# A change to a kernel

A Trainium2 kernel in Tile. Each change is traced through the code before it is run; then its result is given, and at the end why.

## The inputs

From the reference program:

~~~python
D_MODEL = 2048
BATCH = 1
SEQ = 256
DEPTH = 1
ATTN_HEADS = 8
HEAD_DIM = 128
ATTN_WIDTH = ATTN_HEADS * HEAD_DIM
CONV_WIDTH = D_MODEL // 2
CONV_K = 3
MOBA_BLOCK = 256
MOBA_TOP_K = 3
QUERY_CHUNK = 64
D_FF = 4 * D_MODEL
PLE_DIM = 256
RMS_EPS = 1e-6
IN_SIZES = (ATTN_WIDTH, ATTN_WIDTH, ATTN_WIDTH, CONV_WIDTH, CONV_WIDTH, CONV_WIDTH, D_MODEL, D_MODEL)
IN_COLS = sum(IN_SIZES)
kernel_name = 'hybrid_moba_shortconv_block'
_drawn_inputs = setup_inputs
def setup_inputs(seed: int = 0) -> dict:
    key = jax.random.key(seed)
    ks = jax.random.split(key, 16)
    f32 = jnp.float32
    def nrm(k, shape, scale):
        return jax.random.normal(k, shape, f32) * scale
    def gain(k, shape):
        return 1.0 + 0.05 * jax.random.normal(k, shape, f32)
    return {
        'x': nrm(ks[0], (BATCH, SEQ, D_MODEL), 1.0),
        'p': nrm(ks[1], (DEPTH, BATCH, SEQ, PLE_DIM), 1.0),
        'g_mix': gain(ks[2], (DEPTH, D_MODEL)),
        'w_in': nrm(ks[3], (DEPTH, D_MODEL, IN_COLS), D_MODEL ** -0.5),
        'g_q': gain(ks[4], (DEPTH, HEAD_DIM)),
        'g_k': gain(ks[5], (DEPTH, HEAD_DIM)),
        'w_conv': nrm(ks[6], (DEPTH, CONV_K, CONV_WIDTH), CONV_K ** -0.5),
        'w_attn_out': nrm(ks[7], (DEPTH, ATTN_WIDTH, D_MODEL), ATTN_WIDTH ** -0.5),
        'w_conv_out': nrm(ks[8], (DEPTH, CONV_WIDTH, D_MODEL), CONV_WIDTH ** -0.5),
        'w_o': nrm(ks[9], (DEPTH, D_MODEL, D_MODEL), D_MODEL ** -0.5),
        'g_mlp': gain(ks[10], (DEPTH, D_MODEL)),
        'w_up': nrm(ks[11], (DEPTH, D_MODEL, D_FF), D_MODEL ** -0.5),
        'w_down': nrm(ks[12], (DEPTH, D_FF, D_MODEL), D_FF ** -0.5),
        'g_ple': gain(ks[13], (DEPTH, D_MODEL)),
        'w_ple_gate': nrm(ks[14], (DEPTH, D_MODEL, D_MODEL), D_MODEL ** -0.5),
        'w_ple_proj': nrm(ks[15], (DEPTH, PLE_DIM, D_MODEL), PLE_DIM ** -0.5),
    }
def setup_inputs(seed=0):
    import zlib
    import numpy as np
    out = dict(_drawn_inputs(seed))
    spreads = {}
    factors = {'g_q': 8.0, 'g_k': 8.0, 'g_ple': 23.076}
    for name, (base, spread) in spreads.items():
        noise = np.random.default_rng([zlib.crc32(name.encode()), seed]).standard_normal(out[name].shape)
        drawn = base * np.exp(spread * noise) if base else spread * noise
        out[name] = __import__('jax').numpy.asarray(drawn.astype(out[name].dtype))
    for name, factor in factors.items():
        out[name] = (out[name] * factor).astype(out[name].dtype)
    return out
~~~

## The kernel

This version passes the check below.

~~~python
from contextlib import ExitStack
import concourse.bass as bass
import concourse.tile as tile
from concourse import mybir
from concourse.masks import make_causal_mask, make_identity
from concourse._compat import with_exitstack
F32 = mybir.dt.float32
F32R = mybir.dt.float32r
AF = mybir.ActivationFunctionType
ALU = mybir.AluOpType
AX = mybir.AxisListType
PSUM = bass.MemoryType.PSUM
N_BIG = 10
N_SLOT = 52
P = 128
S = 256
D = 2048
NT = S // P
HEADS = 8
HD = 128
CW = 512
KU = 4
UNIT = 2048
HALF = UNIT // 2
EPS = 1e-6
SCALE = HD ** -0.5
MASKED = -3.0e38
G_MIX, G_MLP, G_PLE, G_Q, G_K, W_CONV = 0, 16, 32, 48, 49, 50
N_VEC = W_CONV + 24
@with_exitstack
def hybrid_block_kernel(ctx: ExitStack, tc: tile.TileContext, ins: dict, out: bass.AP):
    nc = tc.nc
    const = ctx.enter_context(tc.tile_pool(name="const", bufs=1))
    wp = ctx.enter_context(tc.tile_pool(name="wp", bufs=N_BIG))
    bp = ctx.enter_context(tc.tile_pool(name="bp", bufs=N_SLOT))
    sm = ctx.enter_context(tc.tile_pool(name="sm", bufs=2))
    pp = ctx.enter_context(tc.tile_pool(name="pp", bufs=1, space=PSUM))
    def big(shape, dtype, name):
        return wp.tile(shape, dtype, tag="big", name=name)
    def slot(shape, dtype, name):
        return bp.tile(shape, dtype, tag="slot", name=name)
    banks = {"acc": [0, 1, 2, 3, 4, 5], "tr": [6, 7]}
    def psum(kind, shape, name):
        i = banks[kind].pop(0)
        banks[kind].append(i)
        return pp.tile(shape, F32, tag=f"b{i}", name=name)
    def bank(name):
        return psum("acc", [P, CW], name)
    vec = const.tile([P, N_VEC], F32, name="vec")
    nc.scalar.dma_start(vec, ins["vec"])
    half = const.tile([P, 8], F32, name="half")
    nc.vector.memset(half, -0.5)
    warm = const.tile([P, 8], F32, name="warm")
    nc.scalar.activation(warm, half, AF.Copy)
    ident = const.tile([P, P], F32, name="ident")
    make_identity(nc, ident)
    ones = const.tile([P, P], F32, name="ones")
    nc.gpsimd.memset(ones, 1.0)
    mask = const.tile([P, 3, P], F32, name="mask")
    make_causal_mask(nc, mask[:, 0, :], MASKED)
    nc.gpsimd.memset(mask[:, 1, :], 0.0)
    make_causal_mask(nc, mask[:, 2, :], MASKED)
    def col(i):
        return vec[:, i:i + 1]
    def rsqrt_mean(dst, sumsq, n, k):
        nc.vector.tensor_scalar(dst, sumsq, 1.0 / n, EPS, op0=ALU.mult, op1=ALU.add)
        nc.gpsimd.tensor_tensor(dst, dst, half[:, :k], op=ALU.pow)
    def split(hi, lo, src, gain=None):
        if gain is None:
            nc.scalar.activation(hi, src, AF.Copy)
            nc.vector.tensor_sub(lo, src, hi.bitcast(F32))
        else:
            nc.scalar.activation(hi, src, AF.Copy, scale=gain)
            nc.vector.scalar_tensor_tensor(lo, src, gain, hi.bitcast(F32), op0=ALU.mult, op1=ALU.subtract)
    def xsplit(xs, k, src, gain=None):
        x = slot([P, 2, S], F32R, "x")
        split(x[:, 0, :], x[:, 1, :], src, gain)
        xs[k] = x
    pending = []
    def run_pending(n):
        for _ in range(min(n, len(pending))):
            pending.pop(0)()
    def parts(name="w"):
        w = big([P, 2, HALF], F32R, name)
        return w[:, 0, :], w[:, 1, :]
    def split_half(raw, step=HALF, between=None):
        hi, lo = parts()
        for i in range(0, HALF, step):
            if between:
                between(i // step)
            split(hi[:, i:i + step], lo[:, i:i + step], raw[:, i:i + step])
        return hi, lo
    def load_unit(w):
        raw = big([P, UNIT], F32, "raw")
        nc.sync.dma_start(raw, w)
        return [split_half(raw[:, h * HALF:(h + 1) * HALF]) for h in range(2)]
    def load_half(w):
        raw = big([P, HALF], F32, "raw")
        nc.sync.dma_start(raw, w)
        return split_half(raw)
    def load_rows(w):
        raw = big([P, UNIT], F32, "raw")
        nc.sync.dma_start(raw.rearrange("p (n f) -> p n f", n=4), w.rearrange("n p f -> p n f"))
        src = raw.rearrange("p (n k m) -> p k n m", n=4, k=KU)
        halves = []
        for h in range(2):
            hi, lo = parts()
            view = [t.rearrange("p (k n m) -> p k n m", n=4, k=2) for t in (hi, lo)]
            split(view[0], view[1], src[:, 2 * h:2 * h + 2])
            halves.append((hi, lo))
        return halves
    def rows(units, xs, name, pops=1):
        nu = len(units)
        ps = [bank(f"ps_{name}_{t}") for t in range(NT)]
        for u, load in enumerate(units):
            wt = load()
            for j in range(KU):
                k = KU * u + j
                hi, lo = (p[:, (j % 2) * CW:(j % 2 + 1) * CW] for p in wt[j // 2])
                for t in range(NT):
                    xh, xl = (xs[k][:, i, t * P:(t + 1) * P] for i in range(2))
                    nc.tensor.matmul(ps[t], xh, hi, start=k == 0, stop=False)
                    nc.tensor.matmul(ps[t], xh, lo, start=False, stop=False)
                    nc.tensor.matmul(ps[t], xl, hi, start=False, stop=k == KU * nu - 1)
            run_pending(pops)
        return ps
    def qkv(c, load=load_unit):
        return [lambda u=u: load(ins["w_qkv"][c, u]) for u in range(4)]
    def tiles(wname, n, us=range(4)):
        w = ins[wname]
        return [lambda u=u: load_rows(w[n:n + 4, :, u * CW:(u + 1) * CW]) for u in us]
    def tile_of(wt, part, i):
        return wt[i // 8][part][:, (i % 8) * P:(i % 8 + 1) * P]
    def cols(wt, xs, name, at=0, nk=16, flush=None):
        ps = bank(f"ps_{name}")
        def high(k):
            nc.tensor.matmul(ps, tile_of(wt, 0, at + k), xs[k].rearrange("p a s -> p (a s)"), start=k == 0, stop=k == nk - 1)
        for k in range(nk - 1):
            if k == flush:
                run_pending(len(pending))
            high(k)
        for k in range(nk):
            nc.tensor.matmul(ps[:, S:], tile_of(wt, 1, at + k), xs[k][:, 0, :], start=False, stop=False)
        high(nk - 1)
        return ps
    def total(dst, ps):
        nc.scalar.activation(dst, ps[:, S:], AF.Copy)
        nc.vector.tensor_add(dst, ps[:, :S], dst)
    def temp(name):
        return sm.tile([P, S], F32, tag="temp", name=name, bufs=8)
    def square_sum(ss, i, src):
        if i == 0:
            nc.scalar.activation(ss, src, AF.Square)
        else:
            sq = sm.tile([P, 2, S], F32, tag="sq", name="sq", bufs=1)
            nc.scalar.activation(sq, src, AF.Square)
            nc.vector.tensor_add(ss, ss, sq)
    def rstd_columns(ss, name):
        ps = psum("tr", [P, NT], f"ps_ss_{name}")
        for t in range(NT):
            for i in range(2):
                nc.tensor.matmul(ps[:, t:t + 1], ss[:, i, t * P:(t + 1) * P], ones[:, 0:1], start=i == 0, stop=i == 1)
        rstd = const.tile([P, NT], F32, name=f"rstd_{name}")
        rsqrt_mean(rstd, ps, D, NT)
        return rstd
    def rstd_rows(rstd, name):
        diag = slot([P, NT, P], F32, f"diag_{name}")
        for t in range(NT):
            nc.vector.tensor_scalar_mul(diag[:, t, :], ident, rstd[:, t:t + 1])
        ps = psum("tr", [P, S], f"ps_rstd_{name}")
        nc.tensor.matmul(ps, ones, diag.rearrange("p t s -> p (t s)"), start=True, stop=True)
        row = const.tile([P, S], F32, name=f"rstd_row_{name}")
        nc.scalar.activation(row, ps, AF.Copy)
        return row
    xT, st0, xraw = {}, {}, {}
    ss0 = slot([P, 2, S], F32, "ss0")
    def load_first(w):
        raw = big([P, UNIT], F32, "raw")
        at = len(xraw)
        for i in range(KU):
            nc.sync.dma_start(raw[:, i * CW:(i + 1) * CW], w[:, i * CW:(i + 1) * CW])
            if i % 2 == 0:
                u = at + i // 2
                xraw[u] = slot([P, 2, S], F32, f"x_{u}")
                src = ins["xT"][u].rearrange("p (k s) -> p k s", s=S)
                if u == 0:
                    for k in range(2):
                        nc.sync.dma_start(xraw[u][:, k, :], src[:, k, :])
                else:
                    nc.sync.dma_start(xraw[u], src)
        def split_x(k):
            xsplit(xT, k, xraw[k // 2][:, k % 2, :], col(G_MIX + k))
        return [split_half(raw[:, h * HALF:(h + 1) * HALF], CW, lambda i: split_x(2 * (at + h) + i)) for h in range(2)]
    def x_stats():
        for u in range(8):
            pending.append(lambda u=u: square_sum(ss0, u, xraw[u]))
        pending.append(lambda: st0.update(col=rstd_columns(ss0, "mix")))
        pending.append(lambda: st0.update(row=rstd_rows(st0["col"], "mix")))
    qs, ks, vs = {}, {}, {}
    def tokens(ps, name):
        parts = []
        for t in range(NT):
            raw = slot([P, CW], F32, f"{name}_{t}")
            nc.scalar.activation(raw, ps[t], AF.Copy, scale=st0["col"][:, t:t + 1])
            parts.append(raw)
        return parts
    def qk_evac(ps, name):
        parts = tokens(ps, name)
        ssq = sm.tile([P, NT, 4], F32, tag="ssqh", name=f"ssq_{name}")
        for t in range(NT):
            junk = sm.tile([P, HD], F32, tag="junk", name="junk", bufs=1)
            for h in range(4):
                nc.scalar.activation(junk, parts[t][:, h * HD:(h + 1) * HD], AF.Square, accum_out=ssq[:, t, h:h + 1])
        rinv = sm.tile([P, NT, 4, 1], F32, tag="rinvh", name=f"rinv_{name}")
        rsqrt_mean(rinv.rearrange("p t h o -> p (t h o)"), ssq.rearrange("p t h -> p (t h)"), HD, NT * 4)
        for t in range(NT):
            heads = parts[t].rearrange("p (h d) -> p h d", d=HD)
            nc.vector.tensor_mul(heads, heads, rinv[:, t].to_broadcast([P, 4, HD]))
        return parts
    attnT = {}
    def head(h):
        c, o = h // 4, (h % 4) * HD
        st = {}
        def qk_transpose():
            ps = psum("tr", [P, 2, S], f"tr_qk_{h}")
            for i, src in enumerate((qs[c], ks[c])):
                for t in range(NT):
                    nc.tensor.transpose(ps[:, i, t * P:(t + 1) * P], src[t][:, o:o + HD], ident)
            qk = slot([P, 2, S], F32, f"qkT_{h}")
            for i, g in enumerate((G_Q, G_K)):
                nc.scalar.activation(qk[:, i, :], ps[:, i, :], AF.Copy, scale=col(g))
            st["qk"] = qk
        def scores():
            qk = st["qk"]
            ps = psum("tr", [P, 3, P], f"ps_s_{h}")
            nc.tensor.matmul(ps[:, 0, :], qk[:, 0, :P], qk[:, 1, :P], start=True, stop=True)
            nc.tensor.matmul(ps[:, 1:3, :], qk[:, 0, P:], qk[:, 1, :], start=True, stop=True)
            s = slot([P, 3, P], F32, f"s_{h}")
            nc.vector.scalar_tensor_tensor(s, ps, SCALE, mask, op0=ALU.mult, op1=ALU.add)
            nmax = sm.tile([P, NT], F32, tag="nmax", name=f"nmax_{h}")
            den = sm.tile([P, NT], F32, tag="den", name=f"den_{h}")
            for t, part in enumerate((s[:, 0, :], s[:, 1:3, :].rearrange("p a b -> p (a b)"))):
                nc.vector.tensor_reduce(nmax[:, t:t + 1], part, axis=AX.X, op=ALU.max, negate=True)
                nc.scalar.activation(part, part, AF.Exp, bias=nmax[:, t:t + 1], accum_out=den[:, t:t + 1])
            nc.vector.reciprocal(den, den)
            nc.vector.tensor_scalar_mul(s[:, 0, :], s[:, 0, :], den[:, 0:1])
            nc.vector.tensor_scalar_mul(s[:, 1:3, :], s[:, 1:3, :], den[:, 1:2])
            st["p"] = s
        def p_transpose():
            ps = psum("tr", [P, 3, P], f"tr_p_{h}")
            for i in range(3):
                nc.tensor.transpose(ps[:, i, :], st["p"][:, i, :], ident)
            pT = slot([P, 3, P], F32, f"pT_{h}")
            nc.scalar.activation(pT, ps, AF.Copy)
            st["pT"] = pT
        def values():
            pT = st["pT"]
            ps = psum("tr", [P, S], f"ps_o_{h}")
            nc.tensor.matmul(ps, vs[c][0][:, o:o + HD], pT[:, 0:2, :], start=True, stop=False)
            nc.tensor.matmul(ps[:, P:], vs[c][1][:, o:o + HD], pT[:, 2, :], start=False, stop=True)
            xsplit(attnT, h, ps)
        pending.extend((qk_transpose, scores, p_transpose, values))
    for c in range(2):
        if c == 0:
            ps_q = rows(qkv(0, load_first), xT, "q0")
            x_stats()
            ps_k = rows(qkv(2), xT, "k0", pops=3)
            qs[c], ks[c] = qk_evac(ps_q, "q0"), qk_evac(ps_k, "k0")
        else:
            qs[c] = qk_evac(rows(qkv(1), xT, "q1"), "q1")
            ks[c] = qk_evac(rows(qkv(3), xT, "k1"), "k1")
        vs[c] = tokens(rows(qkv(4 + c), xT, f"v{c}"), f"v{c}")
        for h in range(4 * c, 4 * c + 4):
            head(h)
    w_in = ins["w_in"]
    row0 = st0["row"]
    convT = {}
    for j in range(8):
        cc, cx, cb = temp("cc"), temp("cx"), temp("cb")
        for i, dst in ((1, cc), (2, cx), (0, cb)):
            total(dst, cols(load_unit(w_in[8 * i + j]), xT, f"conv{i}_{j}"))
            nc.vector.tensor_mul(dst, dst, row0)
            run_pending(1)
        u = sm.tile([P, S + 2], F32, tag="u", name=f"u_{j}")
        nc.gpsimd.memset(u[:, 0:2], 0.0)
        nc.vector.tensor_mul(u[:, 2:], cc, cx)
        y = temp("y")
        nc.scalar.activation(y, u[:, 2:], AF.Copy, scale=col(W_CONV + 16 + j))
        nc.vector.scalar_tensor_tensor(y, u[:, 1:S + 1], col(W_CONV + 8 + j), y, op0=ALU.mult, op1=ALU.add)
        nc.vector.scalar_tensor_tensor(y, u[:, 0:S], col(W_CONV + j), y, op0=ALU.mult, op1=ALU.add)
        nc.vector.tensor_mul(y, y, cb)
        xsplit(convT, j, y)
    def transposed(n, src, done):
        ps = psum("tr", [P, 2, S], f"tr_{n}")
        for i in range(2):
            o = (n + i) % 4 * P
            for t in range(NT):
                nc.tensor.transpose(ps[:, i, t * P:(t + 1) * P], src[t][:, o:o + P], ident)
        done(n, ps)
    mT = {}
    def split_m(n, ps):
        for i in range(2):
            xsplit(mT, n + i, ps[:, i, :])
    for c in range(4):
        gates = []
        for i in range(2):
            ps = rows(tiles("w_in", 24 + 16 * i + 4 * c), xT, f"g{i}_{c}", pops=2)
            g = [slot([P, CW], F32, f"g{i}_{c}_{t}") for t in range(NT)]
            for t in range(NT):
                nc.scalar.activation(g[t], ps[t], AF.Sigmoid, scale=st0["col"][:, t:t + 1])
            gates.append(g)
        run_pending(len(pending))
        for i, xs in enumerate((attnT, convT)):
            ps = rows(tiles("w_branch", 4 * c, range(2 * i, 2 * i + 2)), xs, f"y{i}_{c}")
            for t in range(NT):
                nc.vector.tensor_mul(gates[i][t], ps[t], gates[i][t])
        for t in range(NT):
            nc.vector.tensor_add(gates[0][t], gates[0][t], gates[1][t])
        for n in (4 * c, 4 * c + 2):
            pending.append(lambda n=n, m=gates[0]: transposed(n, m, split_m))
    r = {}
    def add_to_r(n, ps):
        dst = r[n // 2][:, n % 2, :]
        for i in range(2):
            nc.vector.tensor_add(dst, ps[:, i * S:(i + 1) * S], dst)
    for u in range(8):
        r[u] = slot([P, 2, S], F32, f"r_{u}")
        nc.sync.dma_start(r[u], ins["xT"][u].rearrange("p (k s) -> p k s", s=S))
    hT = {}
    ss1 = slot([P, 2, S], F32, "ss1")
    for n in range(16):
        add_to_r(n, cols(load_unit(ins["w_o"][n]), mT, f"o_{n}", flush=12))
        xsplit(hT, n, r[n // 2][:, n % 2, :], col(G_MLP + n))
        if n % 2 == 1:
            square_sum(ss1, n // 2, r[n // 2])
    hP = {}
    row1 = None
    ss2 = slot([P, 2, S], F32, "ss2")
    d = {}
    def end_r(n, ps):
        u = n // 2
        nc.vector.tensor_add(r[u], ps, r[u])
        for i in range(2):
            xsplit(hP, n + i, r[u][:, i, :], col(G_PLE + n + i))
        square_sum(ss2, u, r[u])
    for q in range(4):
        uT = {}
        ready = []
        for n in range(16):
            ready.append(cols(load_unit(ins["w_up"][16 * q + n]), hT, f"up_{q}_{n}"))
            if q == 0 and n == 0:
                rstd1 = rstd_columns(ss1, "mlp")
                continue
            if q == 0 and n == 1:
                row1 = rstd_rows(rstd1, "mlp")
            for ps in ready:
                a = temp("a")
                total(a, ps)
                nc.vector.scalar_tensor_tensor(a, a, 0.0, row1, op0=ALU.max, op1=ALU.mult)
                nc.scalar.activation(a, a, AF.Square)
                xsplit(uT, len(uT), a)
            ready = []
        for c in range(4):
            ps = rows(tiles("w_down", 16 * q + 4 * c), uT, f"dn_{q}_{c}")
            for t in range(NT):
                if q == 0:
                    d[c, t] = slot([P, CW], F32, f"d_{c}_{t}")
                    nc.scalar.activation(d[c, t], ps[t], AF.Copy)
                else:
                    nc.vector.tensor_add(d[c, t], ps[t], d[c, t])
            if q == 3:
                for n in (4 * c, 4 * c + 2):
                    pending.append(lambda n=n, m=(d[c, 0], d[c, 1]): transposed(n, m, end_r))
    praw = slot([P, 2, S], F32, "p")
    nc.sync.dma_start(praw, ins["pT"].rearrange("p (k s) -> p k s", s=S))
    pT = {}
    for k in range(2):
        xsplit(pT, k, praw[:, k, :])
    def finish(n, gate, proj):
        y = temp(f"o_{n}")
        total(y, gate)
        nc.vector.tensor_mul(y, y, row2)
        nc.scalar.activation(y, y, AF.Sigmoid)
        if n < 15:
            z = temp(f"proj_{n}")
            total(z, proj)
        else:
            z = proj[:, :S]
        nc.vector.tensor_mul(y, z, y)
        nc.vector.tensor_add(y, y, r[n // 2][:, n % 2, :])
        nc.sync.dma_start(out[n * P:(n + 1) * P, :], y)
    ready = []
    for n in range(16):
        wt = load_unit(ins["w_ple_gate"][n])
        if n % 4 == 0:
            wproj = load_half(ins["w_ple_proj"][n // 4])
        gate = cols(wt, hP, f"pg_{n}", flush=12)
        if n < 15:
            proj = cols([wproj], pT, f"proj_{n}", at=2 * (n % 4), nk=2)
        else:
            proj = bank("ps_proj_15")
            for k in range(2):
                wh, wl = (p[:, (6 + k) * P:(7 + k) * P] for p in wproj)
                xh, xl = (pT[k][:, i, :] for i in range(2))
                nc.tensor.matmul(proj[:, :S], wh, xh, start=k == 0, stop=False)
                nc.tensor.matmul(proj[:, :S], wh, xl, start=False, stop=False)
                nc.tensor.matmul(proj[:, :S], wl, xh, start=False, stop=k == 1)
        ready.append((n, gate, proj))
        if n == 0:
            rstd2 = rstd_columns(ss2, "ple")
            continue
        if n == 1:
            row2 = rstd_rows(rstd2, "ple")
        for args in ready:
            finish(*args)
        ready = []
def _chunks(w):
    import numpy as _np
    k, n = w.shape
    w = w.reshape(k // (KU * P), KU, P, n // CW, CW).transpose(3, 0, 2, 1, 4)
    return _np.ascontiguousarray(w).reshape(n // CW, k // (KU * P), P, UNIT)
def _tiles(w):
    import numpy as _np
    k, n = w.shape
    w = w.reshape(k // D, 16, P, n // P, P).transpose(0, 3, 2, 1, 4)
    return _np.ascontiguousarray(w).reshape(-1, P, UNIT)
def kernel(**inputs):
    import numpy as _np
    import concourse.bacc as _bacc
    from concourse.bass_utils import run_bass_kernel_spmd as _run
    a = {k: _np.asarray(v) for k, v in inputs.items()}
    def pairs(v):
        t = v.T.reshape(-1, 2, P, S).transpose(0, 2, 1, 3)
        return _np.ascontiguousarray(t).reshape(-1, P, 2 * S)
    lay = {"xT": pairs(a["x"][0]), "pT": pairs(a["p"][0, 0])[0]}
    rows = [a[k][0].reshape(-1, P) for k in ("g_mix", "g_mlp", "g_ple", "g_q", "g_k", "w_conv")]
    lay["vec"] = _np.ascontiguousarray(_np.concatenate(rows, axis=0).T)
    w_in = a["w_in"][0]
    lay["w_qkv"] = _chunks(w_in[:, :3 * HEADS * HD])
    lay["w_in"] = _tiles(w_in[:, 3 * HEADS * HD:])
    lay["w_branch"] = _tiles(_np.concatenate([a["w_attn_out"][0], a["w_conv_out"][0]], axis=0))
    for k in ("w_o", "w_up", "w_down", "w_ple_gate"):
        lay[k] = _tiles(a[k][0])
    w = a["w_ple_proj"][0].reshape(2, P, 4, 4, P).transpose(2, 1, 3, 0, 4)
    lay["w_ple_proj"] = _np.ascontiguousarray(w).reshape(4, P, HALF)
    nc = _bacc.Bacc("TRN2", target_bir_lowering=False, num_devices=1)
    ins = {
        k: nc.dram_tensor(f"in_{k}_dram", v.shape, mybir.dt.from_np(v.dtype), kind="ExternalInput").ap()
        for k, v in lay.items()
    }
    out = nc.dram_tensor("out_dram", (D, S), F32, kind="ExternalOutput").ap()
    with tile.TileContext(nc) as tc:
        hybrid_block_kernel(tc, ins, out)
    r = _run(nc, [{f"in_{k}_dram": v for k, v in lay.items()}], core_ids=[0])
    return _np.ascontiguousarray(r.results[0]["out_dram"].T).reshape(1, S, D)
~~~

## The check

Each version is built for the chip and then run in the instruction-level simulator with its race detector on. The run must end, and the outputs must be finite and agree with the reference within bounds. A version can fail by a data race, a semaphore race, a deadlock, NaN or inf, wrong values, a read of memory that it has not written, or a refusal by the build. The simulator fills memory that was never written with NaN and refuses most reads of bytes that still belong to an earlier tile. Tile gives a tile its slot at its first write; tiles of one tag take their slots in the order in which the code first writes them, while other ready work may be reordered; a deadlock over slots is found when the kernel is built.

## Change 1, to the kernel above

~~~diff
--- before.py
+++ after.py
@@ -10,8 +10,8 @@
 ALU = mybir.AluOpType
 AX = mybir.AxisListType
 PSUM = bass.MemoryType.PSUM
-N_BIG = 10
-N_SLOT = 52
+N_BIG = 11
+N_SLOT = 50
 P = 128
 S = 256
 D = 2048
@@ -35,6 +35,7 @@
     bp = ctx.enter_context(tc.tile_pool(name="bp", bufs=N_SLOT))
     sm = ctx.enter_context(tc.tile_pool(name="sm", bufs=2))
     pp = ctx.enter_context(tc.tile_pool(name="pp", bufs=1, space=PSUM))
+    dram = ctx.enter_context(tc.tile_pool(name="dram", bufs=1, space=bass.MemoryType.DRAM))
     def big(shape, dtype, name):
         return wp.tile(shape, dtype, tag="big", name=name)
     def slot(shape, dtype, name):
@@ -319,58 +320,166 @@
         for n in (4 * c, 4 * c + 2):
             pending.append(lambda n=n, m=gates[0]: transposed(n, m, split_m))
     r = {}
-    def add_to_r(n, ps):
+    def add_to_r(n, src):
         dst = r[n // 2][:, n % 2, :]
         for i in range(2):
-            nc.vector.tensor_add(dst, ps[:, i * S:(i + 1) * S], dst)
+            nc.vector.tensor_add(dst, src[:, i * S:(i + 1) * S], dst)
     for u in range(8):
         r[u] = slot([P, 2, S], F32, f"r_{u}")
         nc.sync.dma_start(r[u], ins["xT"][u].rearrange("p (k s) -> p k s", s=S))
     hT = {}
     ss1 = slot([P, 2, S], F32, "ss1")
+    r_kept = [dram.tile([P, 2, S], F32, tag=f"r{u}", name=f"r_kept_{u}") for u in range(4)]
     for n in range(16):
         add_to_r(n, cols(load_unit(ins["w_o"][n]), mT, f"o_{n}", flush=12))
         xsplit(hT, n, r[n // 2][:, n % 2, :], col(G_MLP + n))
         if n % 2 == 1:
             square_sum(ss1, n // 2, r[n // 2])
+            if n // 2 < 4:
+                nc.sync.dma_start(r_kept[n // 2], r[n // 2])
     hP = {}
     row1 = None
     ss2 = slot([P, 2, S], F32, "ss2")
-    d = {}
+    uT, u_raw, sums, wS = {}, {}, {}, {}
+    banks["acc"], banks["tr"] = [4, 5, 6], [2, 3]
+    prod = {}
+    def load_pair(j):
+        q, k = j // 8, 2 * (j % 8)
+        raw = big([P, UNIT], F32, "raw_s")
+        src = ins["w_down"][16 * q:16 * q + 8, :, k * P:(k + 2) * P]
+        nc.sync.dma_start(raw.rearrange("p (n f) -> p n f", n=8), src.rearrange("n p f -> p n f"))
+        wS[j] = {"raw": raw.rearrange("p (n k m) -> p n k m", n=8, k=2)}
+    def split_first(j):
+        w = wS[j]
+        raw = w["raw"]
+        hi, lo = parts("w_b")
+        view = [t.rearrange("p (k n m) -> p k n m", n=4, k=2) for t in (hi, lo)]
+        split(view[0], view[1], raw[:, 0:4].rearrange("p n k m -> p k n m"))
+        w["B11"], w["B21"] = ((hi[:, i * CW:(i + 1) * CW], lo[:, i * CW:(i + 1) * CW]) for i in range(2))
+        t = big([P, 4, CW], F32, "t_raw")
+        tv = [t[:, i, :].rearrange("p (n m) -> p n m", n=4) for i in range(4)]
+        b11, b12, b21, b22 = raw[:, 0:4, 0], raw[:, 4:8, 0], raw[:, 0:4, 1], raw[:, 4:8, 1]
+        nc.vector.tensor_sub(tv[0], b11, b12)
+        nc.vector.tensor_sub(tv[1], b22, b12)
+        nc.vector.tensor_add(tv[2], b22, tv[0])
+        nc.vector.tensor_sub(tv[3], tv[2], b21)
+        w["t"] = t
+        hi, lo = (slot([P, 4, P], F32R, f"b22_{i}") for i in range(2))
+        split(hi, lo, b22)
+        w["B22"] = tuple(v.rearrange("p n m -> p (n m)") for v in (hi, lo))
+    def split_sums(j, i):
+        hi, lo = parts("w_t")
+        split(hi, lo, wS[j]["t"][:, 2 * i:2 * i + 2, :].rearrange("p a f -> p (a f)"))
+        for n, name in enumerate((("T1", "T3"), ("T2", "T4"))[i]):
+            wS[j][name] = hi[:, n * CW:(n + 1) * CW], lo[:, n * CW:(n + 1) * CW]
+    def sum_u(j):
+        a = u_raw.pop(j)
+        a11, a12, a21, a22 = (a[:, k, t * P:(t + 1) * P] for t in range(2) for k in range(2))
+        s = slot([P, 4, P], F32, "s_raw")
+        nc.vector.tensor_add(s[:, 0, :], a21, a22)
+        nc.vector.tensor_sub(s[:, 1, :], s[:, 0, :], a11)
+        nc.vector.tensor_sub(s[:, 2, :], a11, a21)
+        nc.vector.tensor_sub(s[:, 3, :], a12, s[:, 1, :])
+        hi, lo = (slot([P, 4, P], F32R, f"s_{i}") for i in range(2))
+        split(hi, lo, s)
+        for i in range(4):
+            sums[j, f"S{i + 1}"] = hi[:, i, :], lo[:, i, :]
+    PRODUCTS = ((("P1", "A11", "B11"), ("P2", "A12", "B21")), (("P5", "S1", "T1"), ("P7", "S3", "T3")),
+                (("P6", "S2", "T2"), ("P4", "A22", "T4"), ("P3", "S4", "B22")))
+    def pair_part(j, i):
+        for name, a, b in PRODUCTS[i]:
+            if j == 0:
+                prod[name] = pp.tile([P, CW], F32, tag=f"b{int(name[1]) - 1}", name=name)
+            if a[0] == "A":
+                at = slice((int(a[1]) - 1) * P, int(a[1]) * P)
+                xh, xl = (uT[2 * j + int(a[2]) - 1][:, h, at] for h in range(2))
+            else:
+                xh, xl = sums[j, a]
+            wh, wl = wS[j][b]
+            nc.tensor.matmul(prod[name], xh, wh, start=j == 0, stop=False)
+            nc.tensor.matmul(prod[name], xh, wl, start=False, stop=False)
+            nc.tensor.matmul(prod[name], xl, wh, start=False, stop=j == 31)
+    def evacuated(ps, name):
+        st = slot([P, CW], F32, name)
+        nc.scalar.activation(st, ps, AF.Copy)
+        return st
+    def up_done(k, ps):
+        st = evacuated(ps, "up")
+        a = temp("a")
+        nc.vector.tensor_add(a, st[:, :S], st[:, S:])
+        nc.vector.scalar_tensor_tensor(a, a, 0.0, row1, op0=ALU.max, op1=ALU.mult)
+        if k % 2 == 0:
+            u_raw[k // 2] = slot([P, 2, S], F32, "u_raw")
+        u = u_raw[k // 2][:, k % 2, :]
+        nc.scalar.activation(u, a, AF.Square)
+        xsplit(uT, k, u)
+        if k % 2 == 1:
+            sum_u(k // 2)
+    def enter_ple(u):
+        square_sum(ss2, len(hP), r[u])
+        for i in range(2):
+            xsplit(hP, 2 * u + i, r[u][:, i, :], col(G_PLE + 2 * u + i))
     def end_r(n, ps):
         u = n // 2
         nc.vector.tensor_add(r[u], ps, r[u])
-        for i in range(2):
-            xsplit(hP, n + i, r[u][:, i, :], col(G_PLE + n + i))
-        square_sum(ss2, u, r[u])
-    for q in range(4):
-        uT = {}
-        ready = []
-        for n in range(16):
-            ready.append(cols(load_unit(ins["w_up"][16 * q + n]), hT, f"up_{q}_{n}"))
-            if q == 0 and n == 0:
+        enter_ple(u)
+    def end_products():
+        p1 = evacuated(prod["P1"], "p1")
+        u2, c11, u3, c12, c21, c22 = (slot([P, CW], F32, n) for n in ("u2", "c11", "u3", "c12", "c21", "c22"))
+        nc.vector.tensor_add(u2, prod["P6"], p1)
+        nc.vector.tensor_add(c11, prod["P2"], p1)
+        nc.vector.tensor_add(u3, prod["P7"], u2)
+        nc.vector.tensor_sub(c21, u3, prod["P4"])
+        nc.vector.tensor_sub(c12, u2, prod["P5"])
+        nc.vector.tensor_sub(c22, u3, prod["P5"])
+        nc.vector.tensor_add(c12, c12, prod["P3"])
+        banks["tr"] = [0, 5]
+        for n, m in ((0, (c11, c21)), (2, (c11, c21)), (4, (c12, c22)), (6, (c12, c22))):
+            pending.append(lambda n=n, m=m: transposed(n, m, end_r))
+    queue = [(j, i) for j in range(32) for i in range(3)]
+    ready = []
+    for g in range(96):
+        q, n = g // 24, g % 24
+        if g == 3:
+            banks["acc"] = [7]
+        many = 0 if g < 3 else 1 if g < 88 else 3
+        for j, i in queue[:many + 2] if g >= 2 else ():
+            if i == 0 and j not in wS:
+                load_pair(j)
+        for j, i in queue[:many]:
+            if i == 0:
+                split_first(j)
+            else:
+                split_sums(j, i - 1)
+        if n < 16:
+            ps = cols(load_unit(ins["w_up"][16 * q + n]), {k: hT[k] for k in range(16)}, f"up_{q}_{n}")
+            ready.append((16 * q + n, ps))
+            if g == 0:
                 rstd1 = rstd_columns(ss1, "mlp")
-                continue
-            if q == 0 and n == 1:
-                row1 = rstd_rows(rstd1, "mlp")
-            for ps in ready:
-                a = temp("a")
-                total(a, ps)
-                nc.vector.scalar_tensor_tensor(a, a, 0.0, row1, op0=ALU.max, op1=ALU.mult)
-                nc.scalar.activation(a, a, AF.Square)
-                xsplit(uT, len(uT), a)
-            ready = []
-        for c in range(4):
-            ps = rows(tiles("w_down", 16 * q + 4 * c), uT, f"dn_{q}_{c}")
-            for t in range(NT):
-                if q == 0:
-                    d[c, t] = slot([P, CW], F32, f"d_{c}_{t}")
-                    nc.scalar.activation(d[c, t], ps[t], AF.Copy)
-                else:
-                    nc.vector.tensor_add(d[c, t], ps[t], d[c, t])
-            if q == 3:
-                for n in (4 * c, 4 * c + 2):
-                    pending.append(lambda n=n, m=(d[c, 0], d[c, 1]): transposed(n, m, end_r))
+            else:
+                if g == 1:
+                    row1 = rstd_rows(rstd1, "mlp")
+                for args in ready:
+                    up_done(*args)
+                ready = []
+        else:
+            m = n - 8
+            ps = cols(load_unit(ins["w_down"][16 * q + m]), {k: uT[16 * q + k] for k in range(16)}, f"dn_{q}_{m}")
+            add_to_r(m, evacuated(ps, "dn"))
+            if q == 3 and m % 2 == 1:
+                enter_ple(m // 2)
+        for j, i in queue[:many]:
+            pair_part(j, i)
+        del queue[:many]
+        if not queue and prod:
+            end_products()
+            prod = {}
+        run_pending(1)
+        if g == 84:
+            for u in range(4):
+                r[u] = slot([P, 2, S], F32, f"r_{u}")
+                nc.sync.dma_start(r[u], r_kept[u])
+    banks["acc"] = [1, 2, 3, 4, 6, 7]
     praw = slot([P, 2, S], F32, "p")
     nc.sync.dma_start(praw, ins["pT"].rearrange("p (k s) -> p k s", s=S))
     pT = {}
~~~

### Trace

1. Hunks in order.
 - `N_BIG` goes 10→11 (8 KiB each) and `N_SLOT` 52→50 (2 KiB each).
 - A DRAM pool with one buffer per tag is added.
 - `add_to_r` takes any source; `r[0..3]` are stored to `r_kept`.
 - `banks` become acc [4,5,6], tr [2,3].
 - The MLP becomes a 96-step loop. Output columns 0..1023 come from seven products in b0..b6; columns 1024..2047 come from `cols`.
 - Later acc becomes [7], then [1,2,3,4,6,7], and tr becomes [0,5]. `r[0..3]` are reloaded at g=84.

2. SBUF bytes.
 - big 11·8192 = 90112 and slot 50·2048 = 102400.
 - sm: temp 8192, sq 2048, u 2·1056, junk 512, four small tags 256, in all 13120.
 - const: 320+32+32+512+512+1536+96+3072 = 6112.
 - The sum is 211744. The Trainium skill's SBUF page gives 224−16 KiB usable on trn2, about 212992. It fits with about 1,200 bytes left.

3. Do earlier phases fit in 50 slots? The gates at c=3 are fullest: xT 16, attnT 8, convT 8, mT 12 and the first 2 gates, so 46. The older gates are dead, because `pops=2` runs both transposes after the first unit. In the `w_o` loop, at n=14: mT 16, hT 15, r 4, ss1, so 36. Both fit.

4. Queue schedule. `many` is 1 for g=3..87, so item g−3 runs and pair j takes g=3j+3..3j+5. 85 items are gone by g=87; g=88,89,90 take 3 each and g=91 the last 2. Is `uT[2j+1]` ready? At g=24q+n, n≥3, the need is 16q+2·((n−3)//3)+1 ≤ 16q+n: n=3 needs 1, n=15 needs 9. At n=0..2 of a later quarter, j=8q−1 uses the finished quarter. `sum_u(j)` runs at n=2(j%8)+1, also earlier. Every name is written before its read.

5. Slots in the MLP, in program order, as tiles of a tag are first written in that order. Sums of local pair jj live from n=2jj+1 to n=3jj+5, two slots each.
 - Ordinary quarter, n=15 on entry: hT 16, uT 15, r 4, u_raw 1, sums jj 4..6 6, B22 2, so 44. After `uT[15]`, `s_raw` and its hi/lo, with u_raw dead, 47.
 - q=3 is tighter, because `if g == 84` brings r to 8. At g=85, on entry: 16+13+8+1+6+2 = 46; at `s_0`/`s_1`, 49.
 - At g=86, n=14: hT 16, uT 14, r 8, sums jj 3..6 8, B22 2, so 48. `up` makes 49 and dies at the add into `a`; u_raw makes 49; `uT[62]` makes 50. Exactly 50, then `pair_part` frees jj=3 and its B22.
 - At g=87 B22 is written before `cols`: 16+15+8+1+6+2 = 48; then `cols` is the last reader of hT, so 16 go.
 - `ss1` died at g=0 and `ss2` is first written at g=89, so neither adds here. No cycle.

6. g=88..95: uT 16, r 8, ss2 1, hP growing to 16, sums falling from 8, and seven product tiles at g=91. At g=91: 16+8+1+4+7 plus remaining sums and B22, about 40. At g=95: 16+8+1+14+1 = 40. It fits.

7. big tag. `load_pair(j)` comes at g=3j+1, its raw dies in `split_first` at 3j+3, `t_raw` lives to 3j+5, and `w_b`, `w_t` die in the same step. With raw and two parts from `load_unit`, at most about 6 are live. At g=88: two `w_t`, `w_b`, `t_raw`, raw and two parts, 7. Under 11.

8. PSUM. g=0,1,2 take b4, b5, b6; `rstd_columns` b2, `rstd_rows` b3. All are read by g=2. P1, P2 (b0, b1) open at g=3, P5, P7 (b4, b6) at g=4, P6, P4, P3 (b5, b3, b2) at g=5. Could `cols` collide with them? `banks["acc"] = [7]` at g=3 keeps it on b7, and `evacuated` frees b7 in each step. `start=j == 0` stands only on a product's first matmul, each product owning a bank, so the zero region described in the Trainium skill's PSUM page clears no other group.

9. `end_products` runs at g=91. Each Vector instruction has one PSUM input: `nc.vector.tensor_add(u2, prod["P6"], p1)`, with `p1` copied to SBUF, and likewise the rest. tr [0,5] follows the last reads of P1 and P6; transposes run at g=91..94, after the g=84 reload. The final acc list excludes 0 and 5.

10. Algebra. `tv[0]` = b11−b12, i.e. −T1 of the Winograd form; `tv[2]` = b22−T1 = T2; `tv[3]` = T2−b21 = T4; `tv[1]` = T3. S1=a21+a22, S2=S1−a11, S3=a11−a21, S4=a12−S2. P5 is therefore negated, and `c12 = u2 - P5 + P3`, `c22 = u3 - P5`, `c21 = u3 - P4`, `c11 = P2 + p1` are right. The a order, `for t in range(2) for k in range(2)`, makes the first index token tile and the second k, as in `pair_part`.

11. Weight indices. `_tiles` puts row 16q+n, column k·128+m at w[(16q+k)·128+p, n·128+m]. `load_pair` takes n=0..7 and k=2(j%8), +1, so `raw[:, 0:4, 0]` is b11 and `raw[:, 4:8, 1]` b22. `w_b` in (k n m) order gives B11 then B21. `cols` covers m=8..15 with `r[4..7]`. All 16 outputs are covered once.

12. r round trip. The store follows both `add_to_r` calls of a pair, and the reload reads the same DRAM tile, which Tile orders. `square_sum(ss2, len(hP), r[u])` runs before `xsplit`, so its first call, at g=89, sees 0 and writes. `end_r` and `enter_ple` together fill hP 0..15.

13. Is splitting legal on whole tiles? `split(hi, lo, s)` calls `hi.bitcast(F32)` on a tile, where earlier calls used slices. Tiles are rearranged and indexed directly elsewhere, but no printed line shows a bitcast of one; a small build risk remains. Dtypes match: both matmul operands are float32r, written as such.

14. Precision. The sums are formed in fp32 and split hi/lo like the other operands. Winograd adds some cancellation, a small factor over fp32-level error. The bound is not printed, and this remains a modest doubt.

15. Weighing. No fault was found. The riskiest access is the slot write of `uT[62]` at g=86 with exactly 50 live, closed by `up` dying at the add into `a` and by `ss2` coming only at g=89. The tight SBUF sum, the tile bitcast and the accuracy bound are the remaining doubts. The forecast is a pass.

Verdict before the run: it passes the check (chance of passing: 82 in 100).

### Result

The version passed the check.

## Why change 1 passed

A near version read memory that it had not written, or went out of bounds:

~~~text
RuntimeError: Attempt to read data for sbuf tensor ss2_5029 (id: 571) accessed memory that's potentially conflicting with
  - x_4738 (line 42, id: 542)
~~~

From that version to this one:

~~~diff
--- before.py
+++ after.py
@@ -416,12 +416,12 @@
         if k % 2 == 1:
             sum_u(k // 2)
-    def enter_ple(u, first):
+    def enter_ple(u):
+        square_sum(ss2, len(hP), r[u])
         for i in range(2):
             xsplit(hP, 2 * u + i, r[u][:, i, :], col(G_PLE + 2 * u + i))
-        square_sum(ss2, 0 if first else u + 1, r[u])
     def end_r(n, ps):
         u = n // 2
         nc.vector.tensor_add(r[u], ps, r[u])
-        enter_ple(u, n == 0)
+        enter_ple(u)
     def end_products():
         p1 = evacuated(prod["P1"], "p1")
@@ -468,5 +468,5 @@
             add_to_r(m, evacuated(ps, "dn"))
             if q == 3 and m % 2 == 1:
-                enter_ple(m // 2, False)
+                enter_ple(m // 2)
         for j, i in queue[:many]:
             pair_part(j, i)
~~~

The rule comes from the code and the message: a tile must be written before it is read, and `square_sum` writes `ss` without reading it only when `i == 0`; otherwise `nc.vector.tensor_add(ss, ss, sq)` reads it.

The easiest break is the first use of `ss2`. The pairs no longer arrive as 0, 1, 2, and so on. `enter_ple(m // 2)` first runs at g=89 (n=17, m=9) with u=4. `end_r` for pair 0 comes only at g=91, after `end_products`. The resulting order is 4, 5, 0, 1, 6, 2, 3, 7.

The near version passed `0 if first else u + 1`, so u=4 gave index 5. The add then read `ss2` before any write. The message names `ss2_5029`, overlapping an `x` tile; likely the reader is that add. By the code, pair 0 would later have overwritten the sums of pairs 4 and 5 (not run).

Here `square_sum(ss2, len(hP), r[u])` stands before the `xsplit` calls. `hP` is empty only on the first arrival, so that call writes by `AF.Square`. Later calls see 2, 4, up to 14 and add, whatever the order.

On a chip. No chip run of this version is shown, and a pass in the simulator leaves that open.

The trace in hindsight. Step 12 decided it: the first call "at g=89, sees 0 and writes". Step 15 instead ranked the slot write of `uT[62]` riskiest; its count of 50 stands on recount.

Step 7 is false in "`load_pair(j)` comes at g=3j+1": pair 0 loads at g=2, pair 30 at g=89 and pair 31 at g=90. Its "`t_raw` lives to 3j+5" also fails late: pair 28's ends at g=88, not 89. Its "its raw dies in `split_first` at 3j+3" fails late as well: pairs 29, 30 and 31 are split at g=88, 89 and 90. The peak of 7 at g=88 stands. Step 5's "to n=3jj+5" fails for the same reason for pairs 28 to 31, whose sums are last read at g=88, 89, 90 and 91; its slot counts end at g=87 and stand.

The pass settles for the simulator and build the doubts of steps 2, 13 and 14: space, the whole-tile bitcast and the error bound. Step 14 rested on a bound that is not printed.

To carry over. When a change alters the order in which contributions reach an accumulator tile, check that the call that writes without reading is chosen by first arrival, not by a fixed index.
